# A change to a kernel

A Trainium2 kernel in raw Bass. Each change is traced through the code before it is run; then its result is given, and at the end why.

## The inputs

From the reference program:

~~~python
D_MODEL = 1024
BATCH = 1
SEQ = 256
DEPTH = 1
DEC_BATCH = 1
DEC_SEQ = 512
PAST_LEN = 128
POOL_WINDOWS = (2, 4, 8, 16)
N_POOL_GROUPS = 4
POOL_GROUP_DIM = D_MODEL // 8
POOL_DIM = N_POOL_GROUPS * POOL_GROUP_DIM
N_ATT_HEADS = 8
ATT_HEAD_DIM = D_MODEL // (2 * N_ATT_HEADS)
ATT_V_DIM = 2 * ATT_HEAD_DIM
ATT_DIM = N_ATT_HEADS * ATT_V_DIM
QKV_DIM = 3 * ATT_DIM
IN_DIM = POOL_DIM + QKV_DIM
ROPE_THETA = 10000.0
Q_BLOCK = 128
N_BRANCHES = 2
PEER_HEADS = 8
PEER_KEYS = 128
PEER_EXPERTS = PEER_KEYS * PEER_KEYS
PEER_TOPK = 16
PEER_KEY_DIM = 128
PEER_HALF = PEER_KEY_DIM // 2
TOKEN_CHUNK = 128
NORM_EPS = 1e-6
kernel_name = "hybrid_pool_diffattn_peer_encoder"
_drawn_inputs = setup_inputs
def setup_inputs(seed: int = 0) -> dict:
    key = jax.random.key(seed)
    ks = jax.random.split(key, 32)
    f32 = jnp.float32
    nrm = lambda k, shape, s: jax.random.normal(k, shape, dtype=f32) * s
    L, D = DEPTH, D_MODEL
    return {
        "x_prompt": nrm(ks[0], (BATCH, SEQ, D), 1.0),
        "x_sample": nrm(ks[1], (DEC_BATCH, DEC_SEQ, D), 1.0),
        "c_prompt": nrm(ks[2], (BATCH, D), 1.0),
        "c_sample": nrm(ks[3], (DEC_BATCH, D), 1.0),
        "w_ada": nrm(ks[4], (L, D, 6 * D), D ** -0.5),
        "b_ada": nrm(ks[5], (L, 6 * D), 0.02),
        "g_norm1": 1.0 + nrm(ks[6], (L, D), 0.02),
        "w_in": nrm(ks[7], (L, D, IN_DIM), D ** -0.5),
        "pool_w": nrm(ks[8], (L, N_POOL_GROUPS, POOL_GROUP_DIM, POOL_GROUP_DIM), POOL_GROUP_DIM ** -0.5),
        "pool_scale": 1.0 + nrm(ks[9], (L, POOL_DIM), 0.1),
        "w_pool_out": nrm(ks[10], (L, POOL_DIM, D), POOL_DIM ** -0.5),
        "lam_q1": nrm(ks[11], (L, ATT_HEAD_DIM), 0.1),
        "lam_k1": nrm(ks[12], (L, ATT_HEAD_DIM), 0.1),
        "lam_q2": nrm(ks[13], (L, ATT_HEAD_DIM), 0.1),
        "lam_k2": nrm(ks[14], (L, ATT_HEAD_DIM), 0.1),
        "g_sub": 1.0 + nrm(ks[15], (L, ATT_V_DIM), 0.02),
        "w_att_out": nrm(ks[16], (L, ATT_DIM, D), ATT_DIM ** -0.5),
        "w_gate": nrm(ks[17], (L, D, N_BRANCHES * D), D ** -0.5),
        "b_gate": nrm(ks[18], (L, N_BRANCHES * D), 0.02),
        "w_out": nrm(ks[19], (L, D, D), D ** -0.5),
        "g_norm2": 1.0 + nrm(ks[20], (L, D), 0.02),
        "w_peer_q": nrm(ks[21], (L, D, PEER_HEADS * PEER_KEY_DIM), D ** -0.5),
        "peer_keys": nrm(ks[22], (L, PEER_HEADS, 2, PEER_KEYS, PEER_HALF), PEER_HALF ** -0.5),
        "peer_u": nrm(ks[23], (L, PEER_EXPERTS, D), D ** -0.5),
        "peer_v": nrm(ks[24], (L, PEER_EXPERTS, D), PEER_HEADS ** -0.5),
        "g_final": 1.0 + nrm(ks[25], (D,), 0.02),
    }
def setup_inputs(seed=0):
    import zlib
    import numpy as np
    out = dict(_drawn_inputs(seed))
    spreads = {}
    factors = {'g_norm1': 3.728,
     'lam_k1': 3.525,
     'lam_q2': 3.7,
     'lam_k2': 4.762,
     'g_sub': 15.879,
     'b_gate': 7.79,
     'g_norm2': 9.541,
     'g_final': 7.405}
    for name, (base, spread) in spreads.items():
        noise = np.random.default_rng([zlib.crc32(name.encode()), seed]).standard_normal(out[name].shape)
        drawn = base * np.exp(spread * noise) if base else spread * noise
        out[name] = __import__('jax').numpy.asarray(drawn.astype(out[name].dtype))
    for name, factor in factors.items():
        out[name] = (out[name] * factor).astype(out[name].dtype)
    return out
~~~

## The kernel

This version passes the check below. Parts that the changes do not touch are left out, as marked.

~~~python
from contextlib import ExitStack
import numpy as np
import concourse.bass as bass
from concourse import mybir
F32 = mybir.dt.float32
F32R = mybir.dt.float32r
U32 = mybir.dt.uint32
ALU = mybir.AluOpType
ACT = mybir.ActivationFunctionType
AX = mybir.AxisListType
P = 128
D = 1024
# ... lines 13 to 17 left out
SMAX = max(SEQS)
# ... lines 19 to 26 left out
WIDTH = tuple(P * len(b) for b in PHASES)
Q_FIRST = (0, 4)
GROUP = (0, 0, 1, 1, 1, 1)
FIRST_STEPS = WIDTH[0] // 4
# ... lines 31 to 43 left out
C_ID, C_ONE, C_ROT, C_IOTA, C_EDGE, C_N = 0, 128, 256, 384, 512, 512 + 4 * 16
V_G1, V_G2, V_BADA, V_BGATE, V_PSC, V_GSUB, V_LAM, V_N = 0, 8, 16, 64, 80, 84, 85, 85 + 4 * 64
def after(eng, sem, n):
    if isinstance(n, int) and n <= 0:
        return
    eng.wait_ge(sem, n)
def build(nc, consts, params, rope, keys, pool_w, g_final, x_t, weights, c_rows, table, rows_in, outs):
    with ExitStack() as ctx:
        def sb(name, shape, dt=F32):
            return ctx.enter_context(nc.sbuf_tensor(name, shape, dt))
        def sem(name):
            return ctx.enter_context(nc.semaphore(name))
# ... lines 56 to 65 left out
        ident, ones, rot = cst[:, C_ID:C_ID + P], cst[:, C_ONE:C_ONE + P], cst[:, C_ROT:C_ROT + P]
        iota = cst[:, C_IOTA:C_IOTA + P]
# ... lines 68 to 106 left out
        qkraw = lay(2, SMAX)
        rtmp = lay(SMAX)
        vh = lay(2, SMAX)
        expd = lay(2, 2, SMAX)
# ... lines 111 to 114 left out
        cossin = lay(2, SMAX)
# ... lines 116 to 118 left out
        qk = lay(2, 2, SMAX)
# ... lines 120 to 144 left out
        hot1, hot2, hot2g = (sb(n, [P, 2, 4, P]) for n in ("hot1", "hot2", "hot2g"))
        sel_t = sb("sel_t", [P, 3, 2 * P])
# ... lines 147 to 157 left out
        f_gf, f_gt2 = late[:, 0, :], (whole(hot1[:]), late[:, 1, :])
        x_tok, g_acc = whole(hot2[:]), whole(hot2g[:])
        expert = sel_t[:, 0, P:2 * P].bitcast(U32)
# ... lines 161 to 163 left out
        ps = ctx.enter_context(nc.psum_tensor("ps", [P, 8, 512], F32))
# ... lines 165 to 178 left out
        copied = {k: sem(k + "_copied") for k in "qkv"}
        vt_copied, v_turned = sem("vt_copied"), sem("v_turned")
        rotated = {k: sem(k + "_rotated") for k in "qk"}
        roped = {k: sem(k + "_roped") for k in "qk"}
        scored, maxed, expd_ready, mixed, turned, turned_copied = (
            sem("scored"), sem("maxed"), sem("expd_ready"), sem("mixed"), sem("turned"), sem("turned_copied"))
        pv_done, o_copied = sem("pv_done"), sem("o_copied")
# ... lines 186 to 192 left out
        o_squared, o_summed, o_var, o_rstd, o_normed = (
            sem("o_squared"), sem("o_summed"), sem("o_var"), sem("o_rstd"), sem("o_normed"))
        diag_ready, gt2_done, gt2_copied, gt2_stored = (
            sem("diag_ready"), sem("gt2_done"), sem("gt2_copied"), sem("gt2_stored"))
# ... lines 197 to 204 stand in the diff
        u_in, v_in = [sem("u_in%d" % i) for i in range(4)], [sem("v_in%d" % i) for i in range(4)]
        gate_loaded = [sem("gate_loaded%d" % i) for i in range(2)]
        h_in, h_hi_ready, h_lo_ready = (
            [sem("h_in0"), sem("h_in1")], sem("h_hi_ready"), sem("h_lo_ready"))
# ... lines 209 to 230 left out
        def load_scores(eng, early, s):
            u = s if early else s + 16
            after(eng, score_free, u)
            eng.dma_start(score_in[:].rearrange("p a n -> p (a n)"),
                          score_dram[bass.ds(u, 1)].rearrange("a p n -> (a p) n")
# ... lines 236 to 241 left out
        def _(sp):
# ... lines 243 to 251 left out
            for g, S in enumerate(SEQS):
# ... lines 253 to 258 left out
                sp.dma_start(cossin[:, :, 0:S], rope[:, :, 0:S]).then_inc(group_in, 16)
# ... lines 260 to 349 left out
            for n in range(2):
# ... lines 351 to 355 left out
                if n:
                    sp.wait_ge(hot2g_ready, STEPS)
                    sp.dma_start(x_tok, xg_dram).then_inc(x_in, 16)
                    sp.wait_ge(g_done, STEPS)
# ... lines 360 to 408 left out
        def _(pe):
            mm = nc.tensor.matmul
            pe.wait_ge(consts_in, 32)
            for g, S in enumerate(SEQS):
                B = S // P
# ... lines 414 to 416 left out
                def sum_squares(n0):
                    for c in range(KC):
                        pe.wait_ge(sq_ready, n0 + c + 1)
                        mm(ps[:, 2, 0:S], ones, sq[:, c % 2, 0:S], start=(c == 0),
                           stop=(c == KC - 1)).then_inc(sq_summed, 1)
                def product(bank, w, src, n=KC, normed=False):
                    for k in range(n):
                        if normed:
                            pe.wait_ge(norm_done, KC * g + k + 1)
                        last = mm(ps[:, bank, 0:S], w[:, k, :], src[:, k, 0:S], start=(k == 0), stop=(k == n - 1))
                    return last
                def split_product(bank, tile, k0=0, k1=KC, normed=False):
# ... lines 429 to 431 left out
                    for k in range(k0, k1):
# ... lines 433 to 436 left out
                        for x, (a, c) in enumerate(((wh, xh), (wh, xl), (wl, xh))):
                            last = mm(ps[:, bank, 0:S], a, c, start=k == 0 and x == 0,
                                      stop=k == KC - 1 and x == 2, skip_group_check=True)
                    return last
                def gate_tile(c, m):
                    return 4 + 3 * HEADS + 2 * c + m, 2 if isinstance(c, int) and (c, m) == (1, 0) else m
# ... lines 443 to 451 left out
                def mix_groups(c):
# ... lines 453 to 456 left out
                    mm(ps[:, 7, 0:S], poolw[:, c, :], pdif[:, c, 0:S], start=True, stop=True).then_inc(mix_done, 1)
                def sum_head(m):
                    pe.wait_ge(o_squared, m + 1)
                    after(pe, o_var, m)
                    mm(ps[:, 6, 0:S], ones, sq[:, 0, 0:S], start=True, stop=True).then_inc(o_summed, 1)
# ... lines 462 to 483 stand in the diff
                        after(pe, free_sem, free_n)
                        n, j = 3 * h + (4 + i), i
                        last = split_product(bank, (n, j), int(part[0] * KC), int(part[1] * KC))
                        if part[1] == 1:
                            last.then_inc(proj[x], 1)
                    def turn_v():
                        pe.wait_ge(vt_copied, hg)
                        after(pe, copied["v"], hg - 1)
                        for t in range(B):
                            last = nc.tensor.transpose(ps[:, 7, t * P:(t + 1) * P], vh[:, 0, t * P:(t + 1) * P], ident)
                        last.then_inc(v_turned, 1)
                    def gate_part(j, m, part):
                        last = split_product(zbanks[j][m], gate_tile(j, m), *part)
                        if part[1] == KC:
# ... lines 498 to 512 stand in the diff
                        turn_v()
                        gate_part(0, 0, (0, 4))
                        pe.wait_ge(copied["v"], 8 * g + HEADS)
                        mix_groups(0)
                        mix_groups(1)
                        gate_part(0, 0, (4, 8))
# ... lines 519 to 528 stand in the diff
                        pe.wait_ge(roped["k"], 8 * g + HEADS)
                        gate_part(0, 1, (0, 4))
                        mix_groups(3)
                        gate_part(0, 1, (4, 8))
# ... lines 533 to 542 stand in the diff
                        gate_part(1, 0, (0, 8))
                    if do_att and B > 2:
                        scores(3)
                        turn(2)
                    if do_proj:
                        rotate("k", 1)
                        if B > 2:
                            project("v", 2, 0, part=(1 / B, 3 / B))
                    if do_att and B > 2:
                        turn(3)
                    if do_proj:
                        project("v", 2, 0, part=(1 - 1 / B, 1))
                    if do_att:
                        pe.wait_ge(turned_copied, q0 + B)
                        pe.wait_ge(copied["v"], hg)
                        if do_proj:
                            pe.wait_ge(copied["k"], hg + 1)
                        for kb in range(B):
                            last = mm(ps[:, 1, 0:S], vh[:, 1, kb * P:(kb + 1) * P],
                                      amix_t[:, kb, 0:S], start=(kb == 0), stop=(kb == B - 1))
# ... lines 563 to 569 left out
                sum_head(8 * g + HEADS - 1)
# ... lines 571 to 576 left out
                pe.wait_ge(o_var, 8 * g + 8)
# ... lines 578 to 607 left out
                pe.wait_ge(x1_copied, tbase[g] + B)
# ... lines 609 to 624 left out
                for h in range(HEADS):
# ... lines 626 to 631 left out
                    if g and h == 3:
                        pe.wait_ge(gt2_copied, g + 1)
                        for k in range(KC):
                            last = nc.tensor.transpose(ps[:, 6 + k // 4, (k % 4) * P:(k % 4 + 1) * P],
                                                       obuf[:, k, 3 * P:4 * P], ident)
# ... lines 637 to 641 left out
            def products(out, pairs, start, stop):
                for x, (a, b_) in enumerate(pairs):
                    last = mm(out, a, b_, start=start and x == 0, stop=stop and x == len(pairs) - 1,
                              skip_group_check=True)
                return last
            def score(n, k, t):
                pe.wait_ge(u_lo_ready, k + 1)
                after(pe, gelu_done, k - 1)
# ... lines 650 to 655 left out
            def combine(n, k, t, start=False, stop=False):
# ... lines 657 to 660 left out
                    ch, cl = c_hi[:, j, tb * P:(tb + 1) * P], c_lo[:, j, tb * P:(tb + 1) * P]
                    for f in range(2):
                        vh_, vl = v_hi[:, j, f * 512:(f + 1) * 512], v_lo[:, j, f * 512:(f + 1) * 512]
                        last = products(ps[:, 4 - 2 * n + 2 * tb + f, :], [(ch, vh_), (ch, vl), (cl, vh_)], start, stop)
# ... lines 665 to 672 stand in the diff
                j = t % 2
                for x in range(4):
                    last = mm(ps[:, 2 + j, x * P:(x + 1) * P], hot1[:, j, x, :], hot2g[:, j, x, :],
                              start=True, stop=True)
                last.then_inc(g_done, 1)
            def turn_block(b, bank):
                for x in range(3):
                    last = nc.tensor.transpose(ps[:, bank, x * P:(x + 1) * P],
                                               sel[:, x, (b % 2) * P:(b % 2 + 1) * P], ident)
# ... lines 682 to 690 left out
            def body(n, i, building=None, first=False):
                for t in range(4):
# ... lines 693 to 701 left out
                    elif n:
                        combine(n - 1, k - LAG, t, stop=t == LAG - 1)
                    if building is not None:
                        gate_step(4 * i + (FIRST_STEPS - P // 4 + t), t, building + 1)
# ... lines 706 to 708 left out
            for stage in range(1, 4):
                b = stage + 1
                pe.wait_ge(sel_ready, stage + 1)
                pe.wait_ge(g_copied, FIRST_STEPS + (stage - 1) * P // 4 - 1)
# ... lines 713 to 721 left out
        def _(act):
            A = nc.scalar.activation
            act.wait_ge(consts_in, 32)
            act.wait_ge(c_in, 16)
            for x in range(2):
                A(sigm[:, 4 * x:4 * x + 4], c_row[:, 4 * x:4 * x + 4], ACT.Sigmoid).then_inc(c_sigmoid, 1)
            act.wait_ge(lam_dot, 1)
            A(small[:, 2:4], small[:, 0:2], ACT.Exp).then_inc(lam_exp, 1)
            for g, S in enumerate(SEQS):
                B = S // P
# ... lines 732 to 734 left out
                def squares(n0):
                    for c in range(KC):
                        if c >= 2:
                            act.wait_ge(sq_summed, n0 + c - 1)
                        A(sq[:, c % 2, 0:S], hbuf[:, c, 0:S], ACT.Square).then_inc(sq_ready, 1)
# ... lines 740 to 742 left out
                for c in range(2):
                    act.wait_ge(unit_in[b % 2], 16 * (b // 2 + 1))
                    nc.scalar.copy(w_hi[:, 1 + c, :], ring[:, (b % 2) * UNIT + c * TILE:(b % 2) * UNIT + (c + 1) * TILE]
                                   ).then_inc(w_hi_ready, 1)
                act.wait_ge(var_ready, 2 * g + 1)
                A(rstd[:, 0:S], rstd[:, 0:S], ACT.Sqrt).then_inc(rstd_ready, 1)
                def shift(n, dst, c):
                    act.wait_ge(scaled, KC * (2 * g + n) + c + 1)
                    src = dst if n else hbuf
                    A(dst[:, c, 0:S], src[:, c, 0:S], ACT.Identity, bias=mod[:, 24 * n + c, g:g + 1]
                      ).then_inc(norm_done if n else n_rounded, 1)
                def split_weights(j, u, i, later=0):
                    act.wait_ge(unit_in[u % 2], 16 * later + 16 * (u // 2 + 1))
                    o = (u % 2) * UNIT + i * TILE
                    nc.scalar.copy(w_hi[:, j, :], ring[:, o:o + TILE]).then_inc(w_hi_ready, 1)
                for c in range(KC):
                    shift(0, n_hi, c)
                for c in range(4):
                    act.wait_ge(p_done, 4 * g + c + 1)
                    nc.scalar.copy(pbuf[:, c, PAD:PAD + S], ps[:, c % 2, 0:S]).then_inc(p_copied, 1)
# ... lines 763 to 766 left out
                def root_variance(x):
                    half = ovar[:, x * HEADS // 2:(x + 1) * HEADS // 2, 0:S]
                    act.wait_ge(o_var, 8 * g + (x + 1) * HEADS // 2)
                    A(half, half, ACT.Sqrt).then_inc(o_rstd, 1)
                def load_ada(u, half, home, x):
                    src = weights[bass.ds(u, 1), :, half * UNIT // 2:(half + 1) * UNIT // 2]
                    act.dma_start(home, src.rearrange("a p (k n) -> (a p) k n", k=KC)).then_inc(ada_in[x], 16)
                def load_later(c):
                    act.wait_ge(ada_done, 11 + c if c < 2 else 2 * c + 10)
                    load_ada(ADA_FIRST + 4 + c // 2, c % 2, spare[c % 2], c % 2)
                    load_ada(c // 2, c % 2, shift_home[c % 2], 2 + c % 2)
# ... lines 778 to 789 stand in the diff
                    def turned_out(j):
                        act.wait_ge(turned, q0 + j + 1)
# ... lines 792 to 798 stand in the diff
                            after(act, v_turned, hg)
                            nc.scalar.copy(vh[:, 0, 0:S], ps[:, bank, 0:S]).then_inc(vt_copied, 1)
                        else:
                            after(act, roped[x], hg)
                            nc.scalar.copy(qkraw[:, i, 0:S], ps[:, bank, 0:S]).then_inc(copied[x], 1)
                    def mix_out(c):
                        act.wait_ge(mix_done, 4 * g + c + 1)
                        A(pdif[:, c, 0:S], ps[:, 7, 0:S], ACT.Copy,
# ... lines 807 to 809 left out
                    if do_proj and g == 0:
                        act.wait_ge(ada_done, h + 3)
                        load_ada(ADA_FIRST + (h - par_) // 2, par_, spare[par_], par_)
                    if not do_proj:
                        split_weights(2, b + 10, 0)
                    elif do_att:
# ... lines 816 to 843 stand in the diff
                        for j in range(2, B):
                            turned_out(j)
                            if j + 1 < B:
                                expo(j + 1)
                    if do_proj:
                        raw_out("v", 2, 0)
                    else:
                        root_variance(0)
                    if do_att:
                        act.wait_ge(pv_done, hg)
                        after(act, o_summed, hg - 1)
                        A(sq[:, 0, 0:S], ps[:, 1, 0:S], ACT.Square).then_inc(o_squared, 1)
                        hh = h - 1
                        dst = (obuf[:, hh, 0:S] if isinstance(hh, int)
                               else obuf[:, bass.ds(hh, 1), 0:S].rearrange("p a s -> p (a s)"))
                        nc.scalar.copy(dst, ps[:, 1, 0:S]).then_inc(o_copied, 1)
# ... lines 860 to 874 left out
                for c in range(KC):
# ... lines 876 to 878 left out
                    for m in range(2):
                        last = A(expd[:, c % 2, m, 0:S], ps[:, zbanks[c % 2][m], 0:S], ACT.Sigmoid,
# ... lines 881 to 895 left out
                A(rstd[:, 0:S], rstd[:, 0:S], ACT.Sqrt).then_inc(rstd_ready, 1)
# ... lines 897 to 901 left out
                nc.scalar.copy(gt2row.rearrange("p (a n) -> p a n", a=2), ps[:, 6:8, :]).then_inc(gt2_copied, 1)
                for h in range(HEADS + 1):
                    if h < HEADS:
# ... lines 905 to 907 left out
                        nc.scalar.copy(qh[:, h % 2, 0:S], ps[:, h % 2, 0:S]).then_inc(pq_copied, 1)
                    if g and h == HEADS // 2:
                        act.wait_ge(xg_turned, 1)
                        nc.scalar.copy(xg_row.rearrange("p (a n) -> p a n", a=2), ps[:, 6:8, :]).then_inc(xg_copied, 1)
                    if h:
# ... lines 913 to 917 left out
                        nc.scalar.copy(sc[:, m % 2, 0:2 * S].rearrange("p (a n) -> p a n", n=512),
                                       ps[:, bank:bank + S // 256, :]).then_inc(keyed_copied, 1)
            all_done(act)
            copy = nc.scalar.copy
            def split_u(k, i, n, t):
                act.wait_ge(u_in[t % 4], 16 * i + (16 * (P // 4) * n + 16 * (t // 4 + 1)))
                after(act, s_done, k - 1)
                copy(whole(u_hi[:, t % 2]), raw_u[:, t % 4, :]).then_inc(u_hi_ready, 1)
            def split_v(k, i, n, t):
                act.wait_ge(v_in[(t + 4) % 4], 16 * i + (16 * (P // 4) * n + 16 * ((t + 4) // 4)))
                after(act, v_done, k - 1)
                copy(v_hi[:, t % 2, :], raw_v[:, (t + 4) % 4, :]).then_inc(v_hi_ready, 1)
            def gelu(n, k, t):
                act.wait_ge(s_done, k + 1)
                after(act, c_lo_ready, k - 1)
                A(coef[:, t % 2, 0:WIDTH[n]], ps[:, t % 2, 0:WIDTH[n]], ACT.Gelu).then_inc(gelu_done, 1)
            def split_coef(n, k, t):
                act.wait_ge(coef_ready, k + 1)
                after(act, v_done, k - 1)
                copy(c_hi[:, t % 2, 0:WIDTH[n]], coef[:, t % 2, 0:WIDTH[n]]).then_inc(c_hi_ready, 1)
            def split_h(n):
                act.wait_ge(h_in[n], 16 * (n + 1))
# ... lines 940 to 946 stand in the diff
                last.then_inc(hot2g_ready, 1)
            def copy_gates(s, half, col, t):
                act.wait_ge(g_done, s + 1)
                copy(staged[:, half, :, bass.ds(col, 4)],
# ... lines 951 to 965 left out
            def exp_block(b0, nb, n):
                act.wait_ge(shifted, n)
                v = sel[:, 2, b0 * P:(b0 + nb) * P]
                A(v, v, ACT.Exp).then_inc(exped, 1)
            def take_block(b, bank, done):
                last = copy(sel_t[:, :, (b % 2) * P:(b % 2 + 1) * P], ps[:, bank, 0:3 * P].rearrange("p (x n) -> p x n", x=3))
                if done:
                    last.then_inc(sel_copied, 1)
            def gathered(j, t):
                act.wait_ge(dotted, j + 1)
                after(act, row_used, j - 3)
                A(dot[:, t:t + 1], dot[:, t:t + 1], ACT.Gelu)
                act.drain()
                A(cf[:, t:t + 1], dot[:, t:t + 1], ACT.Copy, scale=gate_g[:, bass.ds(j, 1)]).then_inc(cf_ready, 1)
            exp_block(0, 2, 1)
            split_u(0, 0, 0, 0)
            split_h(0)
            act.wait_ge(sel_turned, 1)
# ... lines 984 to 989 stand in the diff
                if Q:
                    copy_gates(4 * i - 1, 1 - Q % 2, 60, 3)
                    flush(Q - 1)
                staging_free(Q)
# ... lines 994 to 999 left out
            copy_gates(FIRST_STEPS - 1, 1, 60, 3)
            flush(3)
            def norm_y(part, sums, var):
                if part == 1:
                    act.wait_ge(y_ready, 1)
                    for j in range(2):
                        last = A(f_x1a[:, j, :], f_ya[:, j, :], ACT.Square, accum_out=sums[:, j:j + 1])
                    last.then_inc(y_squared, 1)
                else:
                    act.wait_ge(y_var, 1)
                    A(var, var, ACT.Sqrt).then_inc(y_rstd, 1)
            def body(n, i, stage=0, Q=None, opens=False, takes=False, first=False, last=False, prep=None):
                for t in range(4):
                    k = 4 * i + (t + P * n)
                    s = 4 * i + (FIRST_STEPS - P // 4 + t)
# ... lines 1015 to 1079 left out
            A(small[:, 4:8], small[:, 4:8], ACT.Sqrt).then_inc(y_rstd, 1)
        @block.vector
        def _(dve):
            V = nc.vector
            tt, ts, stt = V.tensor_tensor, V.tensor_scalar, V.scalar_tensor_tensor
# ... lines 1085 to 1098 left out
            def search(early, s, col, part):
# ... lines 1100 to 1103 left out
                if part < 2:
                    top16(score_in[:, part, :], cand[:, part].rearrange("p a b -> p (a b)")[:, 0:P], best[:, part, :], besti[:, part, :])
                    if part == 1:
                        dve.drain()
                        V.tensor_copy(bestf[:], besti[:]).then_inc(score_free, 1)
# ... lines 1109 to 1194 left out
            for g, S in enumerate(SEQS):
                B = S // P
# ... lines 1197 to 1199 left out
                def inverse(dst, src, n):
                    ts(dst, src, 1.0 / n, EPS, ALU.mult, ALU.add)
                    dve.drain()
                    return V.reciprocal(dst, dst)
                def norm(n, dst):
# ... lines 1205 to 1207 left out
                    for c in range(KC):
                        stt(out=dst[:, c, 0:S], in0=hbuf[:, c, 0:S], scalar=scl[:, g, n, c:c + 1],
                            in1=rstd[:, 0:S], op0=ALU.mult, op1=ALU.mult).then_inc(scaled, 1)
# ... lines 1211 to 1218 left out
                    silu(1)
                def head_variance(m):
                    dve.wait_ge(o_summed, m + (8 * g + 1))
                    v = ovar[:, bass.ds(m, 1), 0:S].rearrange("p a s -> p (a s)")
                    inverse(v, ps[:, 6, 0:S], P).then_inc(o_var, 1)
# ... lines 1224 to 1234 stand in the diff
                        pe_ = j % 2
                        zs = small[:, 8 + 2 * pe_:10 + 2 * pe_]
                        dve.wait_ge(expd_ready, q0 + j + 1)
                        after(dve, turned, q0 + j - 1)
                        V.reciprocal(zs, zs)
                        dve.drain()
                        ts(expd[:, pe_, 1, 0:S], expd[:, pe_, 1, 0:S], zs[:, 1:2], nlam[:, 0:1], ALU.mult, ALU.mult)
                        dve.drain()
                        stt(out=amix[:, pe_, 0:S], in0=expd[:, pe_, 0, 0:S], scalar=zs[:, 0:1],
                            in1=expd[:, pe_, 1, 0:S], op0=ALU.mult, op1=ALU.add).then_inc(mixed, 1)
                    def rope_(x, i):
                        dst = qk[:, par_, i, 0:S]
                        dve.wait_ge(copied[x], hg + 1)
# ... lines 1248 to 1254 stand in the diff
                        if g == 0 and do_proj:
# ... lines 1256 to 1270 stand in the diff
                    if do_proj:
                        rope_("k", 1)
                    later_unit(1)
                    if do_att:
                        if B > 2:
                            mix(3)
                        if not isinstance(h, int) or h >= 2:
# ... lines 1278 to 1284 left out
                for h in range(HEADS):
# ... lines 1286 to 1289 left out
                    stt(out=obuf[:, h, 0:S], in0=obuf[:, h, 0:S], scalar=gsub[:, 0:1], in1=ovar[:, h, 0:S],
                        op0=ALU.mult, op1=ALU.mult).then_inc(o_normed, 1)
                def branches(c, j):
                    z = zbuf[:, bass.ds(c, 1), 0:S].rearrange("p a s -> p (a s)")
                    att = expd[:, j, 1, 0:S]
                    dve.wait_ge(sig_done, c + (8 * g + 1))
                    tt(z, ps[:, zbanks[j][3], 0:S], expd[:, j, 0, 0:S], ALU.mult)
                    tt(att, ps[:, zbanks[j][2], 0:S], att, ALU.mult)
                    dve.drain()
                    tt(z, z, att, ALU.add).then_inc(z_ready, 1)
# ... lines 1300 to 1304 left out
                with dve.Fori(0, KC // 2 - 1) as i:
                    for j in range(2):
# ... lines 1307 to 1309 left out
                        if g:
                            for x in range(1 + j):
                                for part in range(4):
                                    search(True, 3 * i + (j + x), 48 * i + 16 * (j + x), part)
# ... lines 1314 to 1316 left out
                if g:
                    for part in range(4):
                        search(True, Z_SEARCHES - 1, 16 * (Z_SEARCHES - 1), part)
# ... lines 1320 to 1327 left out
                for c in range(KC):
                    dve.wait_ge(out_done, 8 * g + c + 1)
                    stt(out=hbuf[:, c, 0:S], in0=ps[:, c % 2, 0:S], scalar=mod[:, 16 + c, g:g + 1],
                        in1=obuf[:, c, 0:S], op0=ALU.mult, op1=ALU.add).then_inc(x1_ready, 1)
                for k in range(KC):
                    last = ts(diag[:, k, :], ident, mod[:, 40 + k, g:g + 1], None, ALU.mult)
# ... lines 1334 to 1336 left out
                if g:
                    with dve.Fori(Z_SEARCHES, 16) as i:
                        for part in range(4):
                            search(True, i, 16 * i, part)
            all_done(dve)
            four = (P, 4, P)
            def each(per_token, tok):
                return per_token[:, bass.ds(tok, 4)].unsqueeze(2).broadcast_to(four)
            def hot_keys(s, col, t, taken):
                j = t % 2
                dve.wait_ge(sel_copied, taken)
                after(dve, hot2g_ready, s - 1)
                tt(hot2[:, j], each(sel_t[:, 1, :], col), iota.unsqueeze(1).broadcast_to(four),
                   ALU.is_equal).then_inc(hot2_ready, 1)
# ... lines 1351 to 1366 stand in the diff
                   ALU.subtract).then_inc(u_lo_ready, 1)
            def split_v(k, t, takes_over=False):
                if takes_over:
                    dve.wait_ge(v_lo_ready, k)
                dve.wait_ge(v_hi_ready, k + 1)
                tt(v_lo[:, t % 2, :], raw_v[:, t % 4, :], v_hi[:, t % 2, :].bitcast(F32),
                   ALU.subtract).then_inc(v_lo_ready, 1)
            def split_h(n):
                dve.wait_ge(h_hi_ready, n + 1)
                h = (h_a, h_b)[n]
                tt(whole(h[:, 1]), whole(h_raw[n]), whole(h[:, 0]).bitcast(F32),
                   ALU.subtract).then_inc(h_lo_ready, 1)
            def coefficient(n, k, loaded, t):
# ... lines 1380 to 1383 left out
                tt(c, c, gate_in[:, t % 4 // 2, 0:q, t % 2, :], ALU.mult).then_inc(coef_ready, 1)
            def split_coef(n, k, t):
                dve.wait_ge(c_hi_ready, k + 1)
                w = WIDTH[n]
                tt(c_lo[:, t % 2, 0:w], coef[:, t % 2, 0:w], c_hi[:, t % 2, 0:w].bitcast(F32),
                   ALU.subtract).then_inc(c_lo_ready, 1)
            def shift_block(b0, nb):
                h = nb * HEADS
                v = sel[:, 2, b0 * P:(b0 + nb) * P].rearrange("p (h k) -> p h k", k=TOPK)
                V.tensor_copy(gsum[:, 0:h], v[:, :, 0])
                dve.drain()
                tt(v, v, gsum[:, 0:h].unsqueeze(2).broadcast_to((P, h, TOPK)), ALU.subtract).then_inc(shifted, 1)
            def norm_block(b0, nb, n):
# ... lines 1397 to 1399 left out
                V.tensor_reduce(gsum[:, 0:h], v, AX.X, ALU.add)
                dve.drain()
                V.reciprocal(gsum[:, 0:h], gsum[:, 0:h])
                dve.drain()
                tt(v, v, gsum[:, 0:h].unsqueeze(2).broadcast_to((P, h, TOPK)), ALU.mult).then_inc(sel_ready, 1)
            def find_experts():
                stt(out=expert, in0=sel[:, 0, P:2 * P], scalar=float(P), in1=sel[:, 1, P:2 * P],
                    op0=ALU.mult, op1=ALU.add).then_inc(expert_ready, 1)
            def row_dot(i, t):
                dve.wait_ge(row_in[t], 16 * i + 16)
                V.tensor_tensor_reduce(out=rows[:, t, 0:D], in0=rows[:, t, 0:D], in1=x_tok, scale=1.0, scalar=0.0,
                                       op0=ALU.mult, op1=ALU.add, accum_out=dot[:, t:t + 1]).then_inc(dotted, 1)
            def row_add(j, t, opens=False):
# ... lines 1413 to 1415 left out
                if opens:
                    ts(g_acc, rows[:, t, D:2 * D], cf[:, t:t + 1], None, ALU.mult).then_inc(row_used, 1)
                else:
                    stt(out=g_acc, in0=rows[:, t, D:2 * D], scalar=cf[:, t:t + 1], in1=g_acc,
                        op0=ALU.mult, op1=ALU.add).then_inc(row_used, 1)
            shift_block(0, 2)
            split_u(0, 0)
# ... lines 1423 to 1432 stand in the diff
                    dve.wait_ge(v_done, P)
                    dve.wait_ge(fin_in, 48)
                    for j in range(2):
                        last = tt(f_ya[:, j, :].rearrange("p (a n) -> p a n", a=2), ps[:, 4 + 2 * j:6 + 2 * j, :],
                                  f_gt2[0].rearrange("p (a n) -> p a n", a=2), ALU.mult)
                    last.then_inc(acc_read, 1)
                elif part == 1:
                    dve.drain()
                    tt(f_ya, f_ya, f_x1a, ALU.add).then_inc(y_ready, 1)
                elif part == 2:
                    dve.wait_ge(y_squared, 1)
                    inverse(var, sums, D).then_inc(y_var, 1)
                else:
                    dve.wait_ge(y_rstd, 1)
                    dve.wait_ge(norm_in, 32)
                    for j in range(2):
                        stt(out=f_ya[:, j, :], in0=f_ya[:, j, :], scalar=var[:, j:j + 1], in1=f_gf,
                            op0=ALU.mult, op1=ALU.mult).then_inc(y_final, 1)
            def body(n, i, stage=0, building=False, search_col=None, first=False, last=False, prep=None):
                for t in range(4):
# ... lines 1453 to 1459 left out
                    if building:
                        half = (stage + 1) % 2
                        hot_keys(4 * i + (FIRST_STEPS - P // 4 + t), 16 * i + (P * half - P * stage + 4 * t), t, stage + 1)
# ... lines 1463 to 1517 left out
            tt(g_acc, g_acc, f_x1b[:, 3, :], ALU.add).then_inc(y_ready, 1)
            dve.wait_ge(v_done, 2 * P)
            for j in range(3):
# ... lines 1521 to 1523 left out
                tt(f_yb[:, j, :], f_yb[:, j, :], f_x1b[:, j, :], ALU.add).then_inc(y_ready, 1)
# ... lines 1525 to 1527 left out
            for j in (3, 0, 1, 2):
                y = f_yb[:, j, :] if j < 3 else g_acc
                stt(out=y, in0=y, scalar=small[:, 4 + j:5 + j], in1=f_gf, op0=ALU.mult, op1=ALU.mult).then_inc(y_final, 1)
        @block.gpsimd
        def _(pool):
            G = nc.gpsimd
            for g, S in enumerate(SEQS):
# ... lines 1535 to 1539 left out
                def lower(n, j, u, i):
                    pool.wait_ge(w_hi_ready, n + (SPLIT_TILES * g + 1))
                    o = (u % 2) * UNIT + i * TILE
                    G.tensor_tensor(w_lo[:, j, :], ring[:, o:o + TILE], w_hi[:, j, :].bitcast(F32), ALU.subtract
                                    ).then_inc(w_lo_ready, 1)
                def window(c, w):
                    pool.wait_ge(p_copied, 4 * g + c + 1)
                    src, lo = pbuf[:, c, :], 0
                    for n in range(c + 1):
# ... lines 1549 to 1552 left out
                        G.tensor_tensor(dst[:, lo:L - lo], src[:, lo - back:L - lo - back],
# ... lines 1554 to 1557 left out
                    G.tensor_scalar(mean, mean, 1.0 / w, None, ALU.mult)
                    pool.drain()
                    G.tensor_tensor(mean[:, 0:PAD], mean[:, 0:PAD], edge[:, c, 0:PAD], ALU.mult)
                    G.tensor_tensor(mean[:, S - PAD:S], mean[:, S - PAD:S], edge[:, c, PAD:2 * PAD], ALU.mult)
                    pool.drain()
                    G.tensor_tensor(pdif[:, c, 0:S], mean, pbuf[:, c, PAD:PAD + S], ALU.subtract).then_inc(pool_diff, 1)
# ... lines 1564 to 1579 left out
                        lower(4 + 3 * HEADS + 2 * c + m, 2 if (c, m) == (1, 0) else m, b + 9 + c, m)
                    if g and c >= 2:
                        for x in range(1 + c % 2):
                            load_scores(pool, True, 3 * (c // 2 - 1) + 1 + c % 2 + x)
# ... lines 1584 to 1596 stand in the diff
                    G.tensor_tensor(v_lo[:, t % 2, :], raw_v[:, t, :], v_hi[:, t % 2, :].bitcast(F32), ALU.subtract
                                    ).then_inc(v_lo_ready, 1)
            pool.wait_ge(expert_ready, 1)
            pool.wait_ge(gates_stored[0], 80)
            for j in range(P):
                after(pool, row_used, j - 3)
                G.indirect_dma_start(rows[:, j % 4, :], None, rows_in,
                                     bass.IndirectOffsetOnAxis(ap=expert[:, j:j + 1], axis=0)
# ... lines 1605 to 1680 left out
~~~

## The check

Each version is built for the chip and then run in the instruction-level simulator with its race detector on. The run must end, and the outputs must be finite and agree with the reference within bounds. A version can fail by a data race, a semaphore race, a deadlock, NaN or inf, wrong values, a read of memory that it has not written, or a refusal by the build. The simulator fills memory that was never written with NaN and refuses most reads of bytes that still belong to an earlier tile. The race detector takes semaphore waits and drains, with what follows from them, as order. Queue order serves between TensorE's matmuls and transposes, except in the row-tile case below; on another engine it does not order a compute instruction's write after an earlier compute instruction's read, whatever the distance. It also counts as data races, when nothing orders them, two engines on one PSUM bank and 32-partition quadrant, reads included; two matmuls from different row tiles of one tiling mode into one bank and quadrant; and two Pool instructions in which different Q7 cores both read or both write the same 16 partitions, the cores being counted from each operand's start partition. A wait on an engine's compute instruction covers its earlier compute instructions. Most reads of SBUF or PSUM bytes last written under another tensor's name are refused, padding included.

## Change 1, to the kernel above

~~~diff
--- before.py
+++ after.py
@@ -197,8 +197,7 @@
         score_loaded, score_free = [sem("score_loaded%d" % i) for i in range(2)], sem("score_free")
         shifted, exped, sel_ready, sel_turned, sel_copied, expert_ready = (
             sem("shifted"), sem("exped"), sem("sel_ready"), sem("sel_turned"), sem("sel_copied"), sem("expert_ready"))
-        hot1_ready, hot2_ready, hot2g_ready, last_ready = (
-            sem("hot1_ready"), sem("hot2_ready"), sem("hot2g_ready"), sem("last_ready"))
+        hot1_ready, hot2_ready, hot2g_ready = sem("hot1_ready"), sem("hot2_ready"), sem("hot2g_ready")
         g_done, g_copied = sem("g_done"), sem("g_copied")
         gates_early = sem("gates_early")
         gates_stored = [sem("gates_stored0"), sem("gates_stored1")]
@@ -462,22 +461,25 @@
                 def head(h, par_, do_proj, do_att):
                     hg = 8 * g + h
                     q0 = qbase[g] + (h - 1) * B
+                    two = int(B == 2)
                     def scores(j):
                         if j == 0:
                             for x in "qk":
                                 after(pe, roped[x], hg)
-                        after(pe, expd_ready, q0 + j)
+                        after(pe, expd_ready, q0 + j - two)
                         o = 1 - par_
+                        f = two * j * S
                         for m in range(2):
                             r = slice(HALF * m, HALF * m + HALF)
-                            last = mm(ps[:, 3 + m, 0:S], qk[r, o, 0, j * P:(j + 1) * P], qk[r, o, 1, 0:S],
+                            last = mm(ps[:, 3 + m, f:f + S], qk[r, o, 0, j * P:(j + 1) * P], qk[r, o, 1, 0:S],
                                       start=True, stop=True)
                         last.then_inc(scored, 1)
                     def turn(j):
                         pe.wait_ge(mixed, q0 + j + 1)
-                        after(pe, turned_copied, q0 + j)
+                        after(pe, turned_copied, q0 + j - two)
+                        f = two * j * S
                         for kb in range(B):
-                            last = nc.tensor.transpose(ps[:, 5, kb * P:(kb + 1) * P],
+                            last = nc.tensor.transpose(ps[:, 5, f + kb * P:f + (kb + 1) * P],
                                                        amix[:, j % 2, kb * P:(kb + 1) * P], ident)
                         last.then_inc(turned, 1)
                     def project(x, i, bank, free_sem=None, free_n=0, part=(0, 1)):
@@ -498,15 +500,20 @@
                             last.then_inc(gate_done, 1)
                     def rotate(x, i):
                         pe.wait_ge(copied[x], hg + 1)
-                        if x == "k":
+                        f = two * i * S
+                        if two:
+                            after(pe, roped[x], hg)
+                        elif x == "k":
                             pe.wait_ge(roped["q"], hg + 1)
                         else:
                             after(pe, roped["k"], hg)
-                        mm(ps[:, 2, 0:S], rot, qkraw[:, i, 0:S], start=True, stop=True).then_inc(rotated[x], 1)
+                        mm(ps[:, 2, f:f + S], rot, qkraw[:, i, 0:S], start=True, stop=True).then_inc(rotated[x], 1)
                     if do_att:
                         scores(0)
+                        if two:
+                            scores(1)
                     if do_proj:
-                        project("q", 0, 0, vt_copied, hg, part=(0, 0.75))
+                        project("q", 0, 0, vt_copied, hg, part=(0, 1 - 0.25 * (1 - two)))
                         if do_att:
                             turn_v()
                     else:
@@ -519,10 +526,12 @@
                     if do_att:
                         if not isinstance(h, int) or h >= 2:
                             sum_head(hg - 2)
-                        scores(1)
-                        turn(0)
+                        if not two:
+                            scores(1)
+                            turn(0)
                     if do_proj:
-                        project("q", 0, 0, part=(0.75, 1))
+                        if not two:
+                            project("q", 0, 0, part=(0.75, 1))
                         project("k", 1, 1, o_copied, hg - 1, part=(0, 0.5))
                     else:
                         mix_groups(2)
@@ -533,10 +542,13 @@
                     if do_att:
                         if B > 2:
                             scores(2)
-                        turn(1)
+                        turn(1 - two)
                     if do_proj:
                         rotate("q", 0)
                         project("k", 1, 1, part=(0.5, 1))
+                    if do_att and two:
+                        turn(1)
+                    if do_proj:
                         project("v", 2, 0, copied["q"], hg + 1, part=(0, 1 / B))
                     else:
                         pe.wait_ge(mix_copied, 4 * g + 4)
@@ -665,8 +677,6 @@
                 last.then_inc(v_done, 1)
             def gate_step(s, t, taken):
                 pe.wait_ge(sel_copied, taken)
-                if taken == 1:
-                    pe.wait_ge(last_ready, s + 1)
                 pe.wait_ge(hot1_ready, s + 1)
                 pe.wait_ge(hot2g_ready, s + 1)
                 after(pe, g_copied, s - 1)
@@ -778,12 +788,13 @@
                 def head(h, par_, do_proj, do_att):
                     hg = 8 * g + h
                     q0 = qbase[g] + (h - 1) * B
+                    two = int(B == 2)
                     def expo(j):
                         pe_ = j % 2
                         act.wait_ge(maxed, q0 + j + 1)
                         after(act, mixed, q0 + j - 1)
                         for m in range(2):
-                            last = A(expd[:, pe_, m, 0:S], ps[:, 3 + m, 0:S], ACT.Exp,
+                            last = A(expd[:, pe_, m, 0:S], ps[:, 3 + m, two * j * S:two * j * S + S], ACT.Exp,
                                      bias=small[:, 4 + 2 * pe_ + m:5 + 2 * pe_ + m], scale=HALF ** -0.5,
                                      accum_out=small[:, 8 + 2 * pe_ + m:9 + 2 * pe_ + m])
                         last.then_inc(expd_ready, 1)
@@ -792,7 +803,8 @@
                         if j == 0:
                             after(act, pv_done, hg - 1)
                         nc.scalar.copy(amix_t[:, 0:B, j * P:(j + 1) * P],
-                                       ps[:, 5, 0:S].rearrange("p (b n) -> p b n", n=P)).then_inc(turned_copied, 1)
+                                       ps[:, 5, two * j * S:two * j * S + S].rearrange("p (b n) -> p b n", n=P)
+                                       ).then_inc(turned_copied, 1)
                     def raw_out(x, i, bank):
                         act.wait_ge(proj[x], hg + 1)
                         if x == "v":
@@ -816,28 +828,39 @@
                         split_next(h, par_, 2)
                     if do_att:
                         expo(0)
+                        if two:
+                            expo(1)
+                            if do_proj:
+                                raw_out("q", 0, 0)
                         act.wait_ge(v_turned, hg)
                         after(act, pv_done, hg - 1)
                         nc.scalar.copy(vh[:, 1, 0:S], ps[:, 7, 0:S]).then_inc(copied["v"], 1)
                         if not do_proj:
                             mix_out(0)
                             mix_out(1)
-                        turned_out(0)
-                        expo(1)
+                        if not two:
+                            turned_out(0)
+                            expo(1)
                     if do_proj:
-                        raw_out("q", 0, 0)
+                        if not (two and do_att):
+                            raw_out("q", 0, 0)
                         split_next(h + 1, 1 - par_, 0)
+                        if two and do_att:
+                            turned_out(0)
                     else:
+                        if two:
+                            turned_out(0)
                         mix_out(2)
                         mix_out(3)
-                    if do_att:
+                    if do_att and not two:
                         turned_out(1)
-                        if B > 2:
-                            expo(2)
+                        expo(2)
                     if do_proj:
                         raw_out("k", 1, 1)
                         split_next(h + 1, 1 - par_, 1)
-                    else:
+                    if do_att and two:
+                        turned_out(1)
+                    if not do_proj:
                         act.wait_ge(gate_done, 2 * KC * g + 2)
                         split_weights(1, b + 10, 1)
                     if do_att:
@@ -940,7 +963,7 @@
                 h = (h_a, h_b)[n]
                 copy(whole(h[:, 0]), whole(h_raw[n])).then_inc(h_hi_ready, 1)
             def scale_hot(s, col, t):
-                act.wait_ge(hot2_ready, s + (1 - FIRST_STEPS))
+                act.wait_ge(hot2_ready, s + 1)
                 after(act, g_done, s - 1)
                 for x in range(4):
                     last = A(hot2g[:, t % 2, x, :], hot2[:, t % 2, x, :], ACT.Copy, scale=sel_t[:, 2, bass.ds(col + x, 1)])
@@ -984,6 +1007,7 @@
             for b in range(2):
                 take_block(b, 2 + b, b == 1)
             def early_step(i, Q, t, opens):
+                scale_hot(4 * i + t, 16 * i + 4 * t, t)
                 if not opens:
                     copy_gates(4 * i + (t - 1), Q % 2, 16 * i + (4 * t - 4 - 64 * Q), t + 3)
                     return
@@ -1224,11 +1248,12 @@
                 def head(h, par_, do_proj, do_att):
                     hg = 8 * g + h
                     q0 = qbase[g] + (h - 1) * B
+                    two = int(B == 2)
                     def maxima(j):
                         pe_ = j % 2
                         nm = small[:, 4 + 2 * pe_:6 + 2 * pe_]
                         dve.wait_ge(scored, q0 + j + 1)
-                        V.tensor_reduce(nm, ps[:, 3:5, 0:S], AX.X, ALU.max)
+                        V.tensor_reduce(nm, ps[:, 3:5, two * j * S:two * j * S + S], AX.X, ALU.max)
                         dve.drain()
                         ts(nm, nm, -HALF ** -0.5, None, ALU.mult).then_inc(maxed, 1)
                     def mix(j):
@@ -1248,7 +1273,7 @@
                         after(dve, scored, q0)
                         tt(dst, qkraw[:, i, 0:S], cossin[:, 0, 0:S], ALU.mult)
                         dve.wait_ge(rotated[x], hg + 1)
-                        tt(rtmp[:, 0:S], ps[:, 2, 0:S], cossin[:, 1, 0:S], ALU.mult)
+                        tt(rtmp[:, 0:S], ps[:, 2, two * i * S:two * i * S + S], cossin[:, 1, 0:S], ALU.mult)
                         dve.drain()
                         tt(dst, dst, rtmp[:, 0:S], ALU.add).then_inc(roped[x], 1)
                     def later_unit(i):
@@ -1256,15 +1281,18 @@
                             both_groups(2 * h + 4 * ADA_FIRST, par_, spare[par_], 8 * h + (32 - 8 * par_), i)
                     if do_att:
                         maxima(0)
+                        if two:
+                            maxima(1)
                         mix(0)
-                        maxima(1)
+                        if not two:
+                            maxima(1)
                         mix(1)
-                    later_unit(0)
                     if do_att:
                         if B > 2:
                             maxima(2)
                     if do_proj:
                         rope_("q", 0)
+                    later_unit(0)
                     if do_att and B > 2:
                         mix(2)
                         maxima(3)
@@ -1351,16 +1379,6 @@
                 after(dve, g_done, s - 1)
                 tt(hot1[:, j], each(sel_t[:, 0, :], col), iota.unsqueeze(1).broadcast_to(four),
                    ALU.is_equal).then_inc(hot1_ready, 1)
-            def gated_keys(s, col, t):
-                j = t % 2
-                dve.wait_ge(sel_copied, 1)
-                after(dve, g_done, s - 1)
-                tt(hot1[:, j], each(sel_t[:, 0, :], col), iota.unsqueeze(1).broadcast_to(four),
-                   ALU.is_equal).then_inc(hot1_ready, 1)
-                for x in range(3):
-                    last = ts(hot2g[:, j, x, :], iota, sel_t[:, 1, bass.ds(col + x, 1)], sel_t[:, 2, bass.ds(col + x, 1)],
-                              ALU.is_equal, ALU.mult)
-                last.then_inc(hot2g_ready, 1)
             def split_u(k, t):
                 dve.wait_ge(u_hi_ready, k + 1)
                 tt(whole(u_lo[:, t % 2]), raw_u[:, t % 4, :], whole(u_hi[:, t % 2]).bitcast(F32),
@@ -1423,10 +1441,10 @@
             split_h(0)
             norm_block(0, 2, 1)
             for t in range(4):
-                gated_keys(t, 4 * t, t)
+                hot_keys(t, 4 * t, t, 1)
             with dve.Fori(1, 16) as i:
                 for t in range(4):
-                    gated_keys(4 * i + t, 16 * i + 4 * t, t)
+                    hot_keys(4 * i + t, 16 * i + 4 * t, t, 1)
             def norm_y(part):
                 sums, var = small[:, 0:2], small[:, 4:6]
                 if part == 0:
@@ -1584,13 +1602,6 @@
             with pool.Fori(Z_SEARCHES, 16) as i:
                 load_scores(pool, True, i)
             all_done(pool)
-            def last_keys(s, col, t):
-                pool.wait_ge(sel_copied, 1)
-                after(pool, g_done, s - 1)
-                G.tensor_scalar(hot2g[:, t % 2, 3, :], iota, sel_t[:, 1, col + 3:col + 4],
-                                sel_t[:, 2, col + 3:col + 4], ALU.is_equal, ALU.mult).then_inc(last_ready, 1)
-            for s in range(FIRST_STEPS):
-                last_keys(s, 4 * s, s)
             with pool.Fori(0, 32) as i:
                 for t in range(4):
                     pool.wait_ge(v_hi_ready, 4 * i + (t + 1))
~~~

### Trace

1. The hunks in the diff's order.
 - Semaphores: `last_ready` is dropped.
 - PE `head`: `two = int(B == 2)`. `scores`, `turn` and `rotate` get column offset `two * j * S` (or `i`) in banks 3, 4, 5 and 2, and the `expd_ready`/`turned_copied` thresholds fall by `two`. `scores(1)` moves to directly after `scores(0)`. The q projection becomes one part. `turn(0)` and `turn(1)` move later.
 - PE `gate_step`: the wait on `last_ready` goes.
 - ACT `head`: `expo` and `turned_out` get the offsets. `expo(1)` and `raw_out("q")` move up, and both `turned_out` calls move.
 - ACT `scale_hot`: threshold becomes `s + 1`, and `early_step` now calls it.
 - DVE `head`: `maxima` and `rope_` get the offsets, `maxima(1)` moves before `mix(0)`, and `later_unit(0)` moves after `rope_("q", 0)`.
 - DVE `gated_keys` is replaced by `hot_keys`; Pool `last_keys` is removed.

2. Shapes. `SEQ = 256` and `DEC_SEQ = 512`, with GROUP giving two blocks to group 0 and four to group 1. So g=0 has S=256, B=2, two=1, and g=1 has B=4, two=0. `ps` is `[P, 8, 512]` F32, so one index of dim 1 is a 2 KiB bank. For g=0, j=1, `f` is 256 and the slice is 256:512 of the same bank. No bound is crossed.

3. Column legality. Two groups with `start=True` now share bank 3 (cols 0:256 and 256:512). Each is a single matmul with `start=True, stop=True`, so nothing accumulates after the second clears the bits, and the data of the first stays. Bank 3 is always written from rows 0:64 and bank 4 from rows 64:128, so no bank meets two row tiles in `scores`. This closes on values.

4. Project split. `1 - 0.25 * (1 - two)` is 1.0 for two=1, `int(1.0 * KC)` is 8, and `part[1] == 1` holds, so `proj["q"]` is incremented once. For two=0 it is 0.75, and the later part increments. The counts agree.

5. Order in banks 3 and 4, g=0, first attention trip, h=1: `q0 = qbase[g]`; call it Q. PE issues `scores(0)`, whose last matmul takes `scored` to Q+1. Next comes `scores(1)`, whose only wait is `after(pe, expd_ready, q0 + j - two)` = Q+1-1 = Q, the exponentials of earlier heads. On the first head that is already met. So the PE goes on at once to write `ps[:, 3, 256:512]` and `ps[:, 4, 256:512]`.

6. The DVE meanwhile runs `maxima(0)`: `dve.wait_ge(scored, q0 + j + 1)` = Q+1, then `V.tensor_reduce(nm, ps[:, 3:5, 0:256], ...)`. Q+1 is reached by `scores(0)` alone; `scores(1)` makes it Q+2. Does anything order this read against the write of `scores(1)`? The read would have to wait for Q+2, or the PE for `maxed`/`expd_ready` Q+1. The first is absent by the printed threshold. The second was the old threshold `q0 + j` = Q+1 for j=1, which the diff lowered by one. `maxima(0)` stands first in the DVE's `if do_att:` and its only printed wait is that one. PE writes and DVE reads therefore touch bank 3 (and 4), all four quadrants, unordered. The Trainium skill's PSUM page says a TensorE write and a VectorE read in one bank and quadrant collide even at disjoint columns, so the half-bank split does not help.

7. Second pair in the same banks. `maxima(0)` raises `maxed` to Q+1 and `expo(0)` starts ACT reads of `ps[:, 3 + m, 0:256]`. The DVE goes straight to `maxima(1)`, which waits only for `scored` Q+2 and reads 256:512 of both banks. Reads against reads count too, and nothing printed holds `maxima(1)` back until `expd_ready` Q+1. A second conflict, DVE against ACT.

8. Bank 5. `turn(1)` needs `mixed` Q+2 and `turned_copied` Q+2-1-1 = Q, while `turned_out(0)` reads bank 5 columns 0:256 after `turned` Q+1. PE can write 256:512 while ACT reads. Between `turn(0)` and `turn(1)` lie `rotate("q", 0)` and the rest of project k, whose printed waits concern q (`copied["q"]`, `roped["q"]` of the earlier head), and ACT issues `raw_out("q")` before `turned_out(0)`. So these do not cover that read: a third conflict of the kind.

9. Bank 2. `rotate("k", 1)` now waits `roped["k"]` hg and `copied["k"]` hg+1 instead of `roped["q"]` hg+1. `rope_("q", 0)` reads bank 2 columns 0:256 on `rotated["q"]`. Nothing printed orders that DVE read before the k matmul into 256:512 of bank 2. Same fault again, and it can arise already in head 0, where `do_att` may be off.

10. Could a deadlock come earlier? Steady head: PE reaches `turn(0)` after project q and half of k. `mix(0)` needs `expd_ready` Q+1, from `expo(0)`, needing only `maxed`. `expo(1)` needs `mixed` Q, from the earlier head. `mix(1)` needs `turned` Q, likewise earlier. `raw_out("q")` needs `proj["q"]`, which PE gives before `turn(0)`. `raw_out("k")` follows `turned_out(0)`, and `turn(0)` precedes the rest of k on PE. `turned_out(1)` follows `raw_out("k")`, and PE issues that projection before `turn(1)`. No cycle shows; `split_next` and `both_groups` stand in left-out lines.

11. Gate steps. FIRST_STEPS is 256/4 = 64, matching 4 + 15·4 `hot_keys` calls. First trip s=0: `hot2_ready` becomes 1, `scale_hot(0)` waits 1, writes all four x, raises `hot2g_ready` to 1; `gate_step` waits 1. Middle, s=30: ACT waits `hot2_ready` 31 and `g_done` 29, so step 28, the last user of slot 0, is done. Last, s=63: 64 each. The removed `last_ready` covered x=3, now written by ACT before the increment. `sel_t` column 2 is ordered by `hot_keys` waiting `sel_copied`, through `hot2_ready`. This part holds.

12. Weighing. The PSUM conflicts in steps 6, 7, 8 and 9 are all of one kind and lie in group 0, the first group run. The detector asks for an ordering, not for actual overlap, so they do not depend on timing. The values themselves land in disjoint columns and no hang shows. The forecast is a data race on PSUM banks in group 0's attention: bank 2 (PE k rotation against the DVE's q read) or banks 3 and 4 (`scores(1)` against `maxima(0)`).

Verdict before the run: it fails with a data race (chance of passing: 3 in 100).

### Result

The version failed with a data race.

~~~text
PsumBankConflict: PSUM bank conflict (core 0): PE WRITE(ps) and the earlier DVE READ(ps) both use PSUM bank 2, partitions 0-31, and nothing orders them: the earlier instruction is DVE instruction #60 and engine PE is only synchronized with DVE instructions through #57.
Prior Instruction I-9258 : DVE TensorTensor wait:S[q_rotated]>=1 out=[dt.float32@arena_set+18528:[[26240, 128], [1, 256]]] in=[dt.float32@ps_set+1024:[[4096, 128], [1, 256]], dt.float32@arena_set+25184:[[26240, 128], [1, 256]]] op=AluOpType.mult 
Current Instruction I-914 :  PE Matmult wait:S[k_copied]>=1 out=[dt.float32@ps_set+1280:[[4096, 128], [1, 256]]] in=[dt.float32@arena_set+18016:[[26240, 128], [1, 256]], dt.float32@cst_set+256:[[576, 128], [1, 128]]] start_tensor_calc=True stop_tensor_calc=True tile_size=(128, 128) tile_position=(0, 0)  update:S[k_rotated]++1
~~~

## Trying a fix

Step 9 found it: `rotate("k", 1)` writes bank 2 from `ps_set+1280` while DVE #60, `rope_("q", 0)`, reads from `ps_set+1024`; PE knows DVE only through #57. A repair orders bank 2 through `roped`, and banks 3, 4 and 5 (steps 6 to 8) by filling both halves before reading.

~~~diff
--- before.py
+++ after.py
@@ -467,5 +467,5 @@
                             for x in "qk":
                                 after(pe, roped[x], hg)
-                        after(pe, expd_ready, q0 + j - two)
+                        after(pe, expd_ready, q0 + j - two * j)
                         o = 1 - par_
                         f = two * j * S
@@ -477,5 +477,5 @@
                     def turn(j):
                         pe.wait_ge(mixed, q0 + j + 1)
-                        after(pe, turned_copied, q0 + j - two)
+                        after(pe, turned_copied, q0 + j - two * j)
                         f = two * j * S
                         for kb in range(B):
@@ -502,7 +502,5 @@
                         pe.wait_ge(copied[x], hg + 1)
                         f = two * i * S
-                        if two:
-                            after(pe, roped[x], hg)
-                        elif x == "k":
+                        if x == "k":
                             pe.wait_ge(roped["q"], hg + 1)
                         else:
@@ -792,5 +790,5 @@
                     def expo(j):
                         pe_ = j % 2
-                        act.wait_ge(maxed, q0 + j + 1)
+                        act.wait_ge(maxed, q0 + j + 1 + two * (1 - j))
                         after(act, mixed, q0 + j - 1)
                         for m in range(2):
@@ -800,5 +798,5 @@
                         last.then_inc(expd_ready, 1)
                     def turned_out(j):
-                        act.wait_ge(turned, q0 + j + 1)
+                        act.wait_ge(turned, q0 + j + 1 + two * (1 - j))
                         if j == 0:
                             after(act, pv_done, hg - 1)
@@ -849,8 +847,8 @@
                             turned_out(0)
                     else:
+                        mix_out(2)
+                        mix_out(3)
                         if two:
                             turned_out(0)
-                        mix_out(2)
-                        mix_out(3)
                     if do_att and not two:
                         turned_out(1)
@@ -1253,5 +1251,5 @@
                         pe_ = j % 2
                         nm = small[:, 4 + 2 * pe_:6 + 2 * pe_]
-                        dve.wait_ge(scored, q0 + j + 1)
+                        dve.wait_ge(scored, q0 + j + 1 + two * (1 - j))
                         V.tensor_reduce(nm, ps[:, 3:5, two * j * S:two * j * S + S], AX.X, ALU.max)
                         dve.drain()
~~~

For `two`, writes wait for both earlier reads, and each reader waits for `q0 + 2`; `roped` again orders bank 2 and `rtmp`. In the last head PE puts `mix_groups(3)` before `turn(0)`; its left-out wait is likely for `mix_out(2)`, which stood behind `turned_out(0)`, so moving that copy avoids a likely deadlock. The printed waits form no cycle. Left-out lines, chiefly `split_next` and the early gate steps, remain the risk, so a pass is likely but not sure. Chance of passing: 77 in 100.

The patched version passed the check.

The run confirms the patched version as a whole, in the simulator and not on a chip; no hunk was tested alone. It cures the bank races and keeps scores and turns filled in pairs, but the k rotation again waits for the q read, and each first-half reader waits for both halves. With the readers' waits left as in change 1, restoring `q0 + j` in `scores` and `turn` would by the printed waits also order banks 3, 4 and 5; that was not run, and beside the patch's `q0 + 2` waits it would deadlock. The `mix_groups(3)` wait was guessed.

## Why change 1 failed

The check's text decides the case: two engines on one PSUM bank and quadrant need an order, reads included. In the first kernel `pe.wait_ge(roped["q"], hg + 1)` gave it, since `roped["q"]` is raised after the read. The Trainium skill's PSUM page agrees for the chip: such a write and read raise `PSUM_COLLISION`, disjoint columns included, with wrong data read. Harm needs overlap in time, which nothing printed prevents.

The trace in hindsight. The right cause was reached: step 9 names the pair, and that it "can arise already in head 0". One step holds a false phrase: step 10 says `expo(0)` is "needing only `maxed`", but in a steady head it also waits for `mixed` at Q-1, met by the earlier head, so no cycle follows there.

Step 10 looks at the steady head alone. In the last head of group 0, PE puts `mix_groups(3)` before `turn(0)`, and ACT puts `turned_out(0)` before `mix_out(2)`; whether that closes a cycle rests on the left-out waits of `mix_groups`.

Step 8 rests partly on the left-out waits of `split_product`, and step 11 on the left-out calls of `early_step`. In step 11, "64 each" at s=63 fits `hot2_ready` and `hot2g_ready`; the wait for `g_done` there is 62.

The failing run shows bank 2 alone, since it stopped there. The patched version orders banks 3, 4 and 5 too, so its pass does not show the conflicts of steps 6, 7 and 8 one by one.

To carry over. When a change splits one PSUM bank into column halves and relaxes the waits between their users, check for each pair of engines that waits, directly or through another engine, still order every two accesses to the bank that share a 32-partition quadrant, reads included, starting with the first trip, where a wait for 0 emits nothing.
